# A change to a kernel

A Trainium2 kernel in Tile for eight cores. Each change is traced through the code before it is run; then its result is given, and at the end why.

## The inputs

From the reference program:

~~~python
D_MODEL = 1024
BATCH = 1
SEQ = 256
DEPTH = 2
PLE_DIM = 256
EPS = 1e-6
N_ATTN_HEADS = 8
N_BUCKETS = 32
MAX_DISTANCE = 128
SC_WIDTH = D_MODEL // 2
CONV_WIDTH = 3
SWA_HEADS = N_ATTN_HEADS
SWA_KV_HEADS = 2
SWA_HEAD_DIM = (D_MODEL // 2) // SWA_HEADS
SWA_WINDOW = 128
SWA_BLOCK = 128
SWA_Q_WIDTH = SWA_HEADS * SWA_HEAD_DIM
SWA_KV_WIDTH = SWA_KV_HEADS * SWA_HEAD_DIM
D_IN_EVEN = 3 * SC_WIDTH + SWA_Q_WIDTH + 2 * SWA_KV_WIDTH
MOBA_HEADS = N_ATTN_HEADS
MOBA_HEAD_DIM = D_MODEL // MOBA_HEADS
MOBA_BLOCK = 256
MOBA_TOPK = 3
MOBA_Q_CHUNK = 32
D_FF = ((8 * D_MODEL // 3 + 127) // 128) * 128
N_EXPERTS = 8
TOP_K = 2
D_FF_EXPERT = 7 * D_MODEL // 2
N_EVEN = (DEPTH + 1) // 2
N_ODD = DEPTH // 2
kernel_name = "hybrid_conv_swa_moba_moe_trunk"
_drawn_inputs = setup_float32
def setup_float32(seed: int = 0) -> dict:
    key = jax.random.key(0)
    ks = iter(jax.random.split(key, 40))
    f32 = jnp.float32
    def dense(shape, fan_in):
        return jax.random.normal(next(ks), shape, f32) * (fan_in ** -0.5)
    def gain(shape):
        return 1.0 + 0.05 * jax.random.normal(next(ks), shape, f32)
    return {
        "x": jax.random.normal(next(ks), (BATCH, SEQ, D_MODEL), f32),
        "p": jax.random.normal(next(ks), (DEPTH, BATCH, SEQ, PLE_DIM), f32),
        "rel_bias": 0.5 * jax.random.normal(next(ks), (N_BUCKETS, N_ATTN_HEADS), f32),
        "final_norm": gain((D_MODEL,)),
        "e_norm_mix": gain((N_EVEN, D_MODEL)),
        "e_w_in": dense((N_EVEN, D_MODEL, D_IN_EVEN), D_MODEL),
        "e_conv_w": dense((N_EVEN, CONV_WIDTH, SC_WIDTH), CONV_WIDTH),
        "e_sinks": 0.5 * jax.random.normal(next(ks), (N_EVEN, SWA_HEADS), f32),
        "e_w_out": dense((N_EVEN, SC_WIDTH + SWA_Q_WIDTH, D_MODEL), SC_WIDTH + SWA_Q_WIDTH),
        "e_norm_ffn": gain((N_EVEN, D_MODEL)),
        "e_ffn_gate": dense((N_EVEN, D_MODEL, D_FF), D_MODEL),
        "e_ffn_up": dense((N_EVEN, D_MODEL, D_FF), D_MODEL),
        "e_ffn_down": dense((N_EVEN, D_FF, D_MODEL), D_FF),
        "e_norm_ple": gain((N_EVEN, D_MODEL)),
        "e_ple_gate": dense((N_EVEN, D_MODEL, D_MODEL), D_MODEL),
        "e_ple_proj": dense((N_EVEN, PLE_DIM, D_MODEL), PLE_DIM),
        "o_norm_mix": gain((N_ODD, D_MODEL)),
        "o_w_qkv": dense((N_ODD, D_MODEL, 3 * D_MODEL), D_MODEL),
        "o_w_o": dense((N_ODD, D_MODEL, D_MODEL), D_MODEL),
        "o_norm_ffn": gain((N_ODD, D_MODEL)),
        "o_router": dense((N_ODD, D_MODEL, N_EXPERTS), D_MODEL),
        "o_exp_gate": dense((N_ODD, N_EXPERTS, D_MODEL, D_FF_EXPERT), D_MODEL),
        "o_exp_up": dense((N_ODD, N_EXPERTS, D_MODEL, D_FF_EXPERT), D_MODEL),
        "o_exp_down": dense((N_ODD, N_EXPERTS, D_FF_EXPERT, D_MODEL), D_FF_EXPERT),
        "o_norm_ple": gain((N_ODD, D_MODEL)),
        "o_ple_gate": dense((N_ODD, D_MODEL, D_MODEL), D_MODEL),
        "o_ple_proj": dense((N_ODD, PLE_DIM, D_MODEL), PLE_DIM),
    }
def setup_float32(seed=0):
    import zlib
    import numpy as np
    out = dict(_drawn_inputs(seed))
    spreads = {}
    factors = {'e_sinks': 4.742, 'o_norm_ple': 66.872, 'e_norm_ple': 3.262, 'o_norm_mix': 2.96}
    for name, (base, spread) in spreads.items():
        noise = np.random.default_rng([zlib.crc32(name.encode()), seed]).standard_normal(out[name].shape)
        drawn = base * np.exp(spread * noise) if base else spread * noise
        out[name] = jnp.asarray(drawn.astype(out[name].dtype))
    for name, factor in factors.items():
        out[name] = (out[name] * factor).astype(out[name].dtype)
    return out
def setup_inputs():
    return {k: jnp.asarray(v).astype(jnp.bfloat16) for k, v in setup_float32(0).items()}
~~~

## The kernel

This version passes the check below. Parts that the changes do not touch are left out, as marked.

~~~python
import math
import numpy as np
import concourse.bass as bass
from concourse import mybir
BF = mybir.dt.bfloat16
F32 = mybir.dt.float32
FH = mybir.dt.float16
U32 = mybir.dt.uint32
I32 = mybir.dt.int32
ACTF = mybir.ActivationFunctionType
ALU = mybir.AluOpType
AX = mybir.AxisListType
C8 = ("core_a", "core_b", "hbm")
G8 = [list(range(8))]
NEG = -1.0e30
EPS = 1e-6
def input_shard_spec():
    return {
        "e_ffn_gate": (None, None, C8),
        "e_ffn_up": (None, None, C8),
        "e_ffn_down": (None, C8, None),
        "o_w_o": (None, C8, None),
        "o_exp_gate": (None, C8, None, None),
        "o_exp_up": (None, C8, None, None),
        "o_exp_down": (None, C8, None, None),
    }
def _bucket(d):
    d = np.maximum(d, 0).astype(np.int32)
    me = 16
    sc = np.log(np.maximum(d, me).astype(np.float32) / np.float32(me)) / np.float32(math.log(128 / me))
    large = np.minimum(me + (sc * np.float32(32 - me)).astype(np.int32), 31)
    return np.where(d < me, d, large)
def _consts():
    import ml_dtypes
    x = np.arange(384)
    d = 255 - x
    oh = np.zeros((33, 768))
    for i, hi in enumerate((128, 256)):
        ok = (d >= 0) & (d < hi)
        b = np.where(ok, _bucket(d), 32)
        oh[b, i * 384 + x] = 1.0
    return oh.astype(ml_dtypes.bfloat16)
def kernel(tc, ins, outs):
    nc = tc.nc
    out = outs[0]
    CAP = 96
    oh_d = nc.inline_tensor(_consts(), name="c_oh")
    V, S, T, GP, SY = nc.vector, nc.scalar, nc.tensor, nc.gpsimd, nc.sync
    def allgather(dst, src, pat, **sizes):
        with tc.collective(replica_groups=G8, shared_outs=[dst], sems=1) as cc:
            (r,) = cc.sems
            inc = cc.remote_dma_broadcast_einops(dst, src, remote_sem=r, repeat=pat, sizes=sizes or None)
            cc.wait_inc(r, inc, acquire=[dst])
    def reduce_exchange(dst, src):
        with tc.collective(replica_groups=G8, shared_outs=[dst[:]], sems=1) as cc:
            (r,) = cc.sems
            inc = 0
            for g in range(2):
                inc += cc.remote_dma_broadcast_einops(dst[64 * g:64 * g + 64], src[:, 4 * g:4 * g + 4, :], remote_sem=r, rearrange="R (S p) m f -> S (m p) R f")
            cc.wait_inc(r, inc, acquire=[dst[:]])
    KB8 = 8192
    with tc.manual_schedule(engines={mybir.EngineType.SP, mybir.EngineType.Activation, mybir.EngineType.PE, mybir.EngineType.DVE}), tc.sbuf_pool(name="W", bufs=1) as wpool, tc.sbuf_pool(name="P", bufs=1) as pool, tc.psum_pool(name="PS", bufs=2) as psp:
        _n = [0]
        regions = {"M": [6 * KB8, 99008], "F": [99008, 118272], "E": [118272, 138752], "Q": [138752, 21 * KB8], "G": [0, 3 * KB8]}
        def wtile(shape, dt, off, name):
            _n[0] += 1
            return wpool.tile(shape, dt, name=name + str(_n[0]), offset=off)
        def ra(region, shape, dt=BF, name="e"):
            n = int(np.prod(shape[1:])) * (4 if dt == F32 else 2)
            n = (n + 31) // 32 * 32
            r = regions[region]
            assert r[0] + n <= r[1], (region, name, r, n)
            off = r[0]
            r[0] += n
            return wtile(shape, dt, off, name)
        def sb(shape, dt=BF, name=None, tag=None, bufs=1):
            _n[0] += 1
            nm = (name or "t") + str(_n[0])
            return pool.tile(shape, dt, name=nm, tag=tag or nm, bufs=bufs)
        def wk(name="wk"):
            return sb([128, 256], F32, name=name, tag="wk", bufs=3)
        def tiny(shape, dt=F32, name="ty"):
            return sb(shape, dt, name=name, tag="tiny%d%s" % (int(np.prod(shape[1:])), "h" if dt == FH else ""), bufs=8)
        def xlt(name="xl"):
            return sb([128, 256], FH, name=name, tag="xl", bufs=3)
        def xch(name, dt=FH):
            return sb([128, 8, 256], dt, name=name, tag="xch", bufs=2)
        def snd(name):
            return sb([128, 8, 256], FH, name=name, tag="snd", bufs=1)
        def hnew():
            return sb([128, 256], F32, name="h", tag="h", bufs=2)
        def psA(shape, dt=F32):
            return psp.tile(shape, dt, tag="A", bufs=4, name="psA")
        def psB(shape, dt=F32):
            return psp.tile(shape, dt, tag="B", bufs=1, name="psB")
        def psC(shape, dt=F32):
            return psp.tile(shape, dt, tag="C", bufs=2, name="psC")
        dum = sb([128, 128], name="dum")
        V.memset(dum[:], 0.0)
        dps = psp.tile([128, 512], F32, tag="D", bufs=1, name="psD")
        d0 = dum[:, 0:1]
        def warm(n, w=512):
            for _ in range(n):
                T.matmul(dps[:, 0:w], dum[:], bass.AP(tensor=d0.tensor, offset=d0.offset, ap=[list(d0.ap[0]), [0, w // 128], [1, 128]]), start=True, stop=True)
# ... lines 105 to 108 left out
        iota = pack[:, 512:768]
# ... lines 110 to 117 left out
        GP.iota(iota, pattern=[[1, 256]], base=1, channel_multiplier=0, allow_small_or_imprecise_dtypes=True)
# ... lines 119 to 122 left out
        def rmsL(h, gain, dst, mid=None):
            sq = wk()
            ss = tiny([128, 1])
            V.scalar_tensor_tensor(out=sq[:], in0=h[:], scalar=1.0, in1=h[:], op0=ALU.mult, op1=ALU.mult, accum_out=ss[:])
            ps = psC([128, 1])
            if mid is None:
                warm(3)
            T.matmul(ps[:], gm[:], ss[:], start=True, stop=True)
            if mid is None:
                warm(3)
            hg = wk()
            V.tensor_tensor(out=hg[:, 0:160], in0=h[:, 0:160], in1=gain[:, 0:160], op=ALU.mult)
            V.tensor_tensor(out=hg[:, 160:256], in0=h[:, 160:256], in1=gain[:, 160:256], op=ALU.mult)
            if mid is not None:
                mid()
            rs = tiny([128, 1])
            S.activation(out=rs[:], in_=ps[:], func=ACTF.Ln, bias=epsc[:])
            S.activation(out=rs[:], in_=rs[:], func=ACTF.Exp, scale=-0.5)
            S.activation(out=dst[:, 160:256], in_=hg[:, 160:256], func=ACTF.Copy, scale=rs[:])
            return rs, V.tensor_scalar(out=dst[:, 0:160], in0=hg[:, 0:160], scalar1=rs[:], scalar2=None, op0=ALU.mult)
        def rescale(rs):
            c16 = tiny([128, 1], FH)
            V.tensor_scalar(out=c16[:], in0=rs[:], scalar1=6.2e-5, scalar2=None, op0=ALU.max)
            V.tensor_copy(c32[:], c16[:])
            V.reciprocal(ic[:], c32[:])
            V.tensor_scalar(out=D32[:], in0=id16[:], scalar1=c32[:], scalar2=None, op0=ALU.mult)
            V.tensor_scalar(out=D16[:], in0=id16[:], scalar1=c32[:], scalar2=None, op0=ALU.mult)
        def after(n):
            for _ in range(n):
                i = V.memset(one1[:, 0:1], 1.0)
            return i
        def transL(xn, dst, vec_only=False):
            for s in range(2):
                ps = psC([128, 128], FH)
                T.transpose(ps[:], xn[:, s * 128:(s + 1) * 128], id16[:])
                i = (S.copy if s == 0 and not vec_only else V.tensor_copy)(out=dst[:, s * 128:(s + 1) * 128], in_=ps[:])
            return i
        def sumL(recv, h_old, loads=0):
            ps = psA([128, 256])
            for r in range(8):
                i = T.matmul(ps[:], ident, recv[:, r, :], start=(r == 0), stop=(r == 7))
                if r == 0 and loads:
                    issue(loads, i)
            h = hnew()
            i = V.tensor_tensor(out=h[:], in0=ps[:], in1=h_old[:], op=ALU.add)
            return h, i
        def agview(ag):
            return ag[:].rearrange("p r (s j t u) -> p s j t r u", s=2, j=4, t=2)
        def send_partial(lhs_list, rhs_list, send):
            sv = send[:].rearrange("p (j t) f -> p t j f", t=2)
            n = len(lhs_list)
            regs = [(t, hf, psA([128, 512])) for hf in range(2) for t in (1, 0)]
            for i in range(n - 1):
                for t, hf, ps in regs:
                    T.matmul(ps[:], lhs_list[i](t), rhs_list[i][:, hf * 512:(hf + 1) * 512], start=(i == 0), stop=False)
            for t, hf, ps in regs:
                T.matmul(ps[:], lhs_list[n - 1](t), rhs_list[n - 1][:, hf * 512:(hf + 1) * 512], start=(n == 1), stop=True)
                eng = V.tensor_copy if t == 1 else S.copy
                i_ = eng(out=sv[:, t, 2 * hf:2 * hf + 2, :], in_=ps[:].rearrange("p (j f) -> p j f", j=2))
            return i_
        def att_bias(H, ncol):
            L = []
            for t in (1, 0):
                lo = 128 if t == 0 else 0
                w, nk = ncol - lo, 256 - lo
                ps = psA([128, 260])
                T.matmul(ps[:, 0:w], anti, H[:, lo:ncol], start=True, stop=False)
                L.append((t, w, nk, ps))
            return L
        def att_logits(L, qT, kT):
            for t, w, nk, ps in L:
                T.matmul(ps[:, 0:nk], qT[:, t * 128:(t + 1) * 128], kT[:, 0:nk], start=False, stop=True)
            return L
        def attention(L, vtok, opart, hd, dst, mid=None, late=None):
            PT = sb([128, 3, 128], FH, name="PT", tag="PT")
# ... lines 198 to 231 left out
        def rs_of(h):
            sq = wk()
            ss = tiny([128, 1])
            V.scalar_tensor_tensor(out=sq[:], in0=h[:], scalar=1.0, in1=h[:], op0=ALU.mult, op1=ALU.mult, accum_out=ss[:])
            ps = psC([128, 1])
            T.matmul(ps[:], gm[:], ss[:], start=True, stop=True)
            rs = tiny([128, 1])
            S.activation(out=rs[:], in_=ps[:], func=ACTF.Ln, bias=epsc[:])
            S.activation(out=rs[:], in_=rs[:], func=ACTF.Exp, scale=-0.5, bias=lnh[:])
            return rs
        def hT_start(h, stop=False):
            L = []
            for s in range(2):
                ps = psA([128, 128])
                T.matmul(ps[:], h[:, s * 128:(s + 1) * 128], D32[:], start=True, stop=stop)
                L.append(ps)
            return L
        def hT_add(L, recv):
            for s in range(2):
                for r in range(8):
                    T.matmul(L[s][:], recv[:, r, s * 128:(s + 1) * 128], D16[:], start=False, stop=(r == 7))
        def hT_gain(L, n, dst):
            for s in range(2):
                b = gT[:, 8 * n + s:8 * n + s + 1]
                gv = bass.AP(tensor=b.tensor, offset=b.offset, ap=[list(b.ap[0]), [2, 4], [0, 32]])
                V.tensor_tensor(out=dst[:, s * 128:(s + 1) * 128].rearrange("p (j u) -> p j u", j=4), in0=L[s][:].rearrange("p (j u) -> p j u", j=4), in1=gv, op=ALU.mult)
        def ple(L, n, wgt, pple, h, recv=None):
            if recv is not None:
                hT_add(L, recv)
            rs = rs_of(h)
            S.preload_act_table_set("silu_and_others")
            xT = xlt()
            hT_gain(L, n, xT)
            rc = tiny([128, 1])
            V.tensor_tensor(out=rc[:], in0=rs[:], in1=ic[:], op=ALU.mult)
            ps = psA([128, 256])
            for j in range(4):
                for s in range(2):
                    for jj in range(4):
                        k = 2 * jj + s
                        T.matmul(ps[32 * j:32 * j + 32, :], xT[:, s * 128 + jj * 32:s * 128 + jj * 32 + 32], wgt[:, k, j * 256:(j + 1) * 256],
                                 start=(s == 0 and jj == 0), stop=(s == 1 and jj == 3), tile_position=(0, 32 * j))
            th = wk()
            S.activation(out=th[:], in_=ps[:], func=ACTF.Tanh, scale=rc[:])
            S.preload_act_table_set("natural_log_exp_and_others")
            g1 = wk()
            V.scalar_tensor_tensor(out=g1[:], in0=th[:], scalar=1.0, in1=pple[:], op0=ALU.add, op1=ALU.mult)
            h2 = hnew()
            i = V.tensor_tensor(out=h2[:], in0=g1[:], in1=h[:], op=ALU.add)
            return h2, i
        def gate(dma, on):
            if on is not None:
                tc.add_manual_dep(dma.ins, on.ins.name, mybir.DependencyInfo(mybir.DependencyClass.Sync, mybir.DependencyReason.DATA), reason="pace")
        def pple_load(i, pown, gpid):
            psrc = ins["p"][i, 0].rearrange("(t r u) f -> r t u f", t=2, r=8)
            GP.dma_start(out=pown[:], in_=psrc[bass.ds(gpid, 1)].squeeze(0))
        def pple_of(pown, wproj):
            ps = psC([128, 2, 32], BF)
            for k in range(2):
                T.transpose(ps[:, k, :], pown[:, k * 128:(k + 1) * 128], ident[0:32, 0:32])
            pT = sb([128, 2, 32], name="pT", tag="pT")
            V.tensor_copy(pT[:], ps[:])
            pp = psA([128, 256])
            for j in range(4):
                for k in range(2):
                    T.matmul(pp[32 * j:32 * j + 32, :], pT[:, k, :], wproj[:, k, j * 256:(j + 1) * 256], start=(k == 0), stop=(k == 1), tile_position=(0, 32 * j))
            r = sb([128, 256], F32, name="pple")
            S.activation(out=r[:], in_=pp[:], func=ACTF.Copy, scale=0.5)
            return r
        queue = []
        def issue(n, on=None):
            while n > 0 and queue:
                size, go = queue[0]
                if go.__code__.co_argcount == 0:
                    queue.pop(0)
                    n -= size
                    dma = go()
                else:
                    k = min(size, n, 4)
                    dma = go(size, k)
                    n -= k
                    queue[0] = (size - k, go)
                    if size == k:
                        queue.pop(0)
                gate(dma, on)
                on = None
        def qdma(out_, in_, size=4):
            queue.append((size, lambda: SY.dma_start(out=out_, in_=in_)))
        def qple(tile_, src):
            sv = src.rearrange("(k p) c -> p k c", p=128)
            dv = tile_[:]
            def go(left, k):
                lo = 16 - left
                if lo % 2 or k == 1:
                    c = slice((lo % 2) * 512, (lo % 2) * 512 + 512)
                    d = SY.dma_start(out=dv[:, lo // 2, c], in_=sv[:, lo // 2, c])
                    if k > 1:
                        go(left - 1, k - 1)
                    return d
                n = k // 2
                d = SY.dma_start(out=dv[:, lo // 2:lo // 2 + n, :], in_=sv[:, lo // 2:lo // 2 + n, :])
                if k % 2:
                    go(left - 2 * n, 1)
                return d
            queue.append((16, go))
        def qchunk(lst, c, unit, kind):
            def go(left, k):
                if lst[c] is None:
                    lst[c] = wtile([128, 8, 512], BF, unit * KB8, "w" + kind)
                lo = 8 - left
                if kind == "d":
                    i0 = c * 8 + lo
                    n = min(k, 28 - i0 % 28)
                    src = ins["o_exp_down"][0, 0].rearrange("(b p) d -> p b d", p=128)
                    for o, m in ((0, n), (n, k - n)):
                        if m:
                            h_, b0 = (i0 + o) // 28, (i0 + o) % 28
                            i = SY.dma_start(out=lst[c][:, lo + o:lo + o + m, :], in_=src[:, b0:b0 + m, h_ * 512:h_ * 512 + 512])
                            d = d if o else i
                    return d
                nm = "o_exp_gate" if kind == "g" else "o_exp_up"
                src = ins[nm][0, 0].rearrange("(k p) f -> p k f", p=128)[:, lo:lo + k, c * 512:(c + 1) * 512]
                return SY.dma_start(out=lst[c][:, lo:lo + k, :], in_=src)
            queue.append((8, go))
        send = snd("send")
        if True:
            S.preload_act_table_set("natural_log_exp_and_others")
            x = ra("M", [128, 2, 1024], name="x")
            xr = ins["x"][0].rearrange("(t p) d -> p t d", p=128)
            S.dma_start(out=x[:, 0, :], in_=xr[:, 0, :])
            SY.dma_start(out=x[:, 1, :], in_=xr[:, 1, :])
            gm1 = ra("M", [1, 1024], name="gm1")
            S.dma_start(out=gm1[:], in_=ins["e_norm_mix"][0:1, :])
            oh = ra("M", [33, 768], name="oh")
            S.dma_start(out=oh[:], in_=oh_d[:, :])
            pid = SY.partition_id()
            gpid = GP.partition_id()
            rb = ra("M", [33, 2], name="rb")
            V.memset(rb[:], NEG)
            SY.dma_start(out=rb[0:32, 0:1], in_=ins["rel_bias"][:, bass.ds(pid, 1)])
            gsb = ra("M", [1, 768], name="gsb")
            one1 = sb([1, 128], name="one1")
            V.memset(one1[:], 1.0)
            id16 = sb([128, 128], FH, name="id16")
            V.tensor_copy(id16[:], ident)
            for a in range(4):
                b0 = ident[32 * a:32 * a + 32, 32 * a:32 * a + 1]
                bv = bass.AP(tensor=b0.tensor, offset=b0.offset, ap=[list(b0.ap[0]), [0, 4], [1, 32]])
                V.tensor_scalar(out=gm[32 * a:32 * a + 32, :].rearrange("p (b v) -> p b v", b=4), in0=bv, scalar1=1.0 / 1024, scalar2=None, op0=ALU.mult)
            D32 = sb([128, 128], F32, name="D32")
            D16 = sb([128, 128], FH, name="D16")
# ... lines 383 to 386 left out
            for hh in range(2):
                gp_ = psA([128, 512])
                T.matmul(gp_[:], one1[:], gm1[:, hh * 512:(hh + 1) * 512], start=True, stop=True)
                gps.append(gp_)
            pgs = []
            for i in range(2):
# ... lines 393 to 406 left out
            dcw = ra("M", [64, 3, 64], name="dcw")
            x0 = ra("M", [128, 256], name="x0")
            xsrc = ins["x"][0].rearrange("(t r u) (j f) -> r j t u f", t=2, r=8, j=4)
            for j in range(4):
                GP.dma_start(out=x0[32 * j:32 * j + 32, :], in_=xsrc[bass.ds(gpid, 1), j].squeeze(0))
            g4 = ra("M", [4, 4, 256], name="g4")
            for i, nm in enumerate(("e_norm_ffn", "o_norm_mix", "o_norm_ffn")):
                GP.dma_start(out=g4[:, i, :], in_=ins[nm][0].rearrange("(j f) -> j f", j=4))
            GP.dma_start(out=g4[:, 3, :], in_=ins["final_norm"].rearrange("(j f) -> j f", j=4))
            pown0 = sb([32, 256], name="pown")
            pown1 = sb([32, 256], name="pown")
            pple_load(0, pown0, gpid)
            pple_load(1, pown1, gpid)
            g_ffn0, g_mix1 = ra("Q", [128, 256], name="gain"), ra("Q", [128, 256], name="gain")
            g_ffn1, g_fin = sb([128, 256], name="gain"), sb([128, 256], name="gain")
            g24 = ra("Q", [24, 128], name="g24")
            for i, nm in enumerate(("e_norm_ple", "o_norm_ple", "o_norm_ffn")):
                GP.dma_start(out=g24[8 * i:8 * i + 8, :], in_=ins[nm][0].rearrange("(c p) -> c p", p=128))
            gT = sb([128, 24], F32, name="gT")
            wr32 = sb([128, 8, 8], F32, name="wr32")
            wr = ra("M", [8, 1024], name="wr")
            GP.dma_start(out=wr[:], in_=ins["o_router"][0].rearrange("(c p) e -> c (p e)", c=8))
            wout = ra("M", [128, 1024], name="wout")
            for hf in range(2):
                SY.dma_start(out=wout[64 * hf:64 * hf + 64, :], in_=ins["e_w_out"][0, bass.ds(pid * 64 + 512 * hf, 64), :])
            wfg = ra("F", [128, 8, 352], name="wfg")
            wfu = ra("F", [128, 8, 352], name="wfu")
            SY.dma_start(out=wfg[:], in_=ins["e_ffn_gate"][0].rearrange("(k p) c -> p k c", p=128))
            wfd = ra("F", [128, 3, 1024], name="wfd")
            qdma(wfd[:, 0:2, :], ins["e_ffn_down"][0, 0:256, :].rearrange("(b p) d -> p b d", p=128))
            qdma(wfd[0:96, 2, :], ins["e_ffn_down"][0, 256:352, :], 2)
            wpg = ra("E", [128, 8, 1024], name="wpg")
            wpp = ra("E", [128, 2, 1024], name="wpp")
            qdma(wpp[:], ins["e_ple_proj"][0].rearrange("(k p) c -> p k c", p=128))
            qple(wpg, ins["e_ple_gate"][0])
            wqkv = ra("Q", [128, 8, 3, 128], name="wqkv")
            qsrc = ins["o_w_qkv"][0].rearrange("(k p) c -> p k c", p=128)
            for i in range(3):
                qdma(wqkv[:, :, i, :], qsrc[:, :, bass.ds(i * 1024 + pid * 128, 128)])
            wo = ra("Q", [128, 1024], name="wo")
            qdma(wo[:], ins["o_w_o"][0], 2)
            for c in range(7):
                qchunk(wg, c, 2 * c, "g")
                qchunk(wu, c, 2 * c + 1, "u")
            for c in range(7):
                qchunk(wd, c, 14 + c, "d")
            xT = ra("M", [128, 8, 256], FH, name="xT")
            xn = ra("M", [128, 2, 1024], FH, name="xn")
            rss = []
            for t in range(2):
                ss = tiny([128, 1])
                if t == 0:
                    S.activation(out=xn[:, t, :], in_=x[:, t, :], func=ACTF.Square, accum_out=ss[:])
                else:
                    V.scalar_tensor_tensor(out=xn[:, t, :], in0=x[:, t, :], scalar=1.0, in1=x[:, t, :], op0=ALU.mult, op1=ALU.mult, accum_out=ss[:])
                rs = tiny([128, 1])
                ms = tiny([128, 1])
                S.activation(out=ms[:], in_=ss[:], func=ACTF.Ln, bias=epsc[:], scale=1.0 / 1024)
                S.activation(out=rs[:], in_=ms[:], func=ACTF.Exp, scale=-0.5)
                rss.append(rs)
            warm(1)
            for t in range(2):
# ... lines 469 to 510 left out
            def conv():
                V.tensor_tensor(out=cu[:], in0=zu[0:64, :], in1=cs[:], op=ALU.mult)
                V.tensor_copy(out=vt[:], in_=zv[:])
                yc = psA([64, 256])
                for i in range(3):
                    d = i
                    T.matmul(yc[:, d:256], dcw[:, 2 - i, :], cu[:, 0:256 - d], start=(i == 0), stop=(i == 2))
                return yc
            def conv_out(yc):
                V.tensor_tensor(out=mixT[0:64, :], in0=yc[:], in1=bs[:], op=ALU.mult)
            attention(Lg, vt, 64, 64, mixT, mid=conv, late=conv_out)
            si = send_partial([lambda t: mixT[:, t * 128:(t + 1) * 128]], [wout], send)
            issue(5, si)
            recv = xch("recv")
            reduce_exchange(recv, send)
            gains = (g_ffn0, g_mix1, g_ffn1, g_fin)
            def gain(i):
                ps = psA([128, 256])
                T.matmul(ps[:], sel4[:], g4[:, i, :], start=True, stop=True)
                (S.copy if i % 2 else V.tensor_copy)(out=gains[i][:], in_=ps[:])
            gain(0)
            warm(6)
            h, hi = sumL(recv, x0, 7)
            xl = xlt()
            rs, _ = rmsL(h, g_ffn0, xl)
            xlT = xlt()
            ti = transL(xl, xlT)
            issue(28, after(7))
            rescale(rs)
            gps_ = psC([128, 24], BF)
            T.transpose(gps_[:], g24[:], ident[0:24, 0:24])
            wps = psC([128, 8, 8], BF)
# ... lines 543 to 554 left out
            for b in range(3):
                m = 128 if b < 2 else 96
                ps = (psA if b < 2 else psB)([128, 2, 256])
                for g, w in ((0, wfg), (1, wfu)):
                    for k in range(8):
                        T.matmul(ps[0:m, g, :], w[:, k, b * 128:b * 128 + m], av[:, k % 2, k // 2], start=(k == 0), stop=(k == 7))
                th = wk()
                S.activation(out=th[0:m], in_=ps[0:m, 0, :], func=ACTF.Silu)
                ai = V.tensor_tensor(out=act[0:m, b, :], in0=th[0:m], in1=ps[0:m, 1, :], op=ALU.mult)
            S.preload_act_table_set("natural_log_exp_and_others")
            mk = lambda b, m: (lambda t: act[0:m, b, t * 128:(t + 1) * 128])
            send2 = snd("send2")
            si = send_partial([mk(0, 128), mk(1, 128), mk(2, 96)], [wfd[:, 0, :], wfd[:, 1, :], wfd[0:96, 2, :]], send2)
            issue(5, si)
            warm(7)
            recv2 = xch("recv2")
            reduce_exchange(recv2, send2)
            pple0 = pple_of(pown0, wpp)
            hL = hT_start(h)
            h, hi = sumL(recv2, h, 18)
            h, hi = ple(hL, 0, wpg, pple0, h, recv2)
            xl = xlt()
            rs, _ = rmsL(h, g_mix1, xl)
            xlT = xlt()
            ti = transL(xl, xlT)
            issue(22, after(7))
            rescale(rs)
# ... lines 582 to 604 left out
            def vtrans():
                for t in range(2):
                    T.transpose(pvt[:, t, :], vT[:, t * 128:(t + 1) * 128], id16[:])
                V.tensor_copy(out=vt[:], in_=pvt[:])
# ... lines 609 to 619 left out
        if True:
            xl = xlt()
            pl_ = psC([32, 8])
            def route():
                x32 = wk()
                hT_gain(hL, 2, x32)
                for k in range(8):
                    o = (k % 2) * 128 + (k // 2) * 32
                    T.matmul(pl_[:], x32[:, o:o + 32], wr32[:, k, :], start=(k == 0), stop=(k == 7))
            rs, ni = rmsL(h, g_ffn1, xl, mid=route)
            rc = tiny([128, 1])
            V.tensor_tensor(out=rc[:], in0=rs[:], in1=ic[:], op=ALU.mult)
            xa = xch("xa")
            gc = sb([128, 2], F32, name="gc")
            with tc.collective(replica_groups=G8, shared_outs=[xa[:], gc[:]], sems=2) as cc:
                inc0 = cc.remote_dma_broadcast_einops(xa[:], xl[:], remote_sem=cc.sems[0], repeat="R (m p) f -> S (R p) m f", sizes={"p": 16})
                top = sb([32, 8], F32, name="top")
                V.max(out=top[:], in_=pl_[:])
                gap = tiny([32, 1])
                V.tensor_tensor(out=gap[:], in0=top[:, 1:2], in1=top[:, 0:1], op=ALU.subtract)
                e21 = sb([32, 1], F32, name="e21")
                S.activation(out=e21[:], in_=gap[:], func=ACTF.Exp, scale=rc[0:32])
                idx = sb([32, 8], U32, name="idx")
                V.max_index(out=idx[:], in_max=top[:], in_values=pl_[:])
                idf = sb([32, 2], F32, name="idf")
                V.tensor_scalar(out=idf[:], in0=idx[:, 0:2], scalar1=1.0, scalar2=None, op0=ALU.add)
                den = sb([32, 1], F32, name="den")
                V.tensor_scalar(out=den[:], in0=e21[:], scalar1=1.0, scalar2=None, op0=ALU.add)
                ga = sb([32, 8], F32, name="ga")
                V.tensor_scalar(out=ga[:], in0=iota[0:32, 0:8], scalar1=idf[:, 0:1], scalar2=None, op0=ALU.is_equal)
                gb = sb([32, 8], F32, name="gb")
                V.tensor_scalar(out=gb[:], in0=iota[0:32, 0:8], scalar1=idf[:, 1:2], scalar2=e21[:], op0=ALU.is_equal, op1=ALU.mult)
                gw = sb([32, 1], F32, name="gw")
                V.reciprocal(gw[:], den[:])
                gab = sb([32, 8], F32, name="gab")
                gti = V.tensor_tensor(out=gab[:], in0=ga[:], in1=gb[:], op=ALU.add)
                gt = sb([32, 8], F32, name="gt")
                V.tensor_scalar(out=gt[:], in0=gab[:], scalar1=gw[:], scalar2=None, op0=ALU.mult)
                warm(11)
                issue(1000, gti)
                rescale(rs)
                inc1 = cc.remote_dma_broadcast_einops(gc[:], gt[:], remote_sem=cc.sems[1], rearrange="R (t p) S -> S (R p) t", sizes={"t": 2})
                cc.wait_inc(cc.sems[0], inc0, acquire=[xa[:]])
                cc.wait_inc(cc.sems[1], inc1, acquire=[gc[:]])
            S.preload_act_table_set("silu_and_others")
            maskb = sb([128, 2], name="maskb")
            V.tensor_scalar(out=maskb[:], in0=gc[:], scalar1=0.0, scalar2=None, op0=ALU.is_gt)
            pp = psC([128, 2])
            T.matmul(pp[:], upper, maskb[:], start=True, stop=False)
            T.matmul(pp[:, 1:2], ones, maskb[:, 0:1], start=False, stop=True)
            pcnt = psC([128, 1])
            for t in range(2):
# ... lines 672 to 674 left out
            pos = sb([128, 2], F32, name="pos")
            V.tensor_copy(pos[:], pp[:])
            warm(3)
            xe2 = sb([128, 8, 64], FH, name="xe2")
# ... lines 679 to 694 left out
            def scatter_sel():
                for t in range(2):
                    V.tensor_scalar(out=selg[:, t, :], in0=iota[:, 0:CAP], scalar1=pos[:, t:t + 1], scalar2=gc[:, t:t + 1], op0=ALU.is_equal, op1=ALU.mult)
                pst = psC([128, 2, 128], FH)
                for t in range(2):
                    T.transpose(pst[0:CAP, t, :], selg[:, t, :], id16[:])
                V.tensor_copy(sgT[0:CAP], pst[0:CAP])
            actm = sb([128, 28, CAP], FH, name="actm", tag="actm")
            for b in range(14):
# ... lines 704 to 708 left out
                        for k in range(8):
                            T.matmul(pz[:, i, :], w[f0 // 512][:, k, f0 % 512:f0 % 512 + 128], xe[:, k, :], start=(k == 0), stop=(k == 7))
                th = sb([128, 2, CAP], F32, name="thm", tag="wk", bufs=3)
                S.activation(out=th[:], in_=pg[:], func=ACTF.Silu)
                if b == 3:
                    scatter_sel()
                V.tensor_tensor(out=actm[:, b * 2:b * 2 + 2, :], in0=th[:], in1=pu[:], op=ALU.mult)
            wpp = ra("G", [128, 2, 1024], name="wpp")
            wpg = ra("G", [128, 8, 1024], name="wpg")
            qdma(wpp[:], ins["o_ple_proj"][0].rearrange("(k p) c -> p k c", p=128))
            qple(wpg, ins["o_ple_gate"][0])
            issue(12)
            ysb = ra("G", [128, 1024], FH, name="ysb")
            yT = ra("G", [128, 8, CAP], FH, name="yT")
            send4 = snd("send4")
            recv4 = xch("recv4")
            sv4 = send4[:].rearrange("p (j t) f -> p t j f", t=2)
            def y_turn(g, yps):
                (V.tensor_copy if g else S.copy)(out=yT[:, 4 * g:4 * g + 4, :], in_=yps[:])
            def y_trans(g):
                pty = psC([128, 4, 128], FH)
                for m in range(4):
                    T.transpose(pty[0:CAP, m, :], yT[:, g * 4 + m, :], id16[:])
                pf = pty[0:CAP].rearrange("p m f -> p (m f)")
                o = g * 512
                V.tensor_copy(out=ysb[0:CAP, o:o + 256], in_=pf[:, 0:256])
                S.copy(out=ysb[0:CAP, o + 256:o + 512], in_=pf[:, 256:512])
            def y_scatter(g):
                o = g * 512
                for t in (1, 0):
                    ps = psA([128, 512])
                    T.matmul(ps[:], sgT[0:CAP, t, :], ysb[0:CAP, o:o + 512], start=True, stop=True)
                    i_ = (V.tensor_copy if t == 1 else S.copy)(out=sv4[:, t, 2 * g:2 * g + 2, :], in_=ps[:].rearrange("p (j f) -> p j f", j=2))
                return i_
            with tc.collective(replica_groups=G8, shared_outs=[recv4[:], ovs[:]], sems=2) as cc:
                inc = 0
                incf = cc.remote_dma_broadcast_einops(ovs[:], ovf[:], remote_sem=cc.sems[1], repeat="R p f -> S p (R f)")
                for g in range(2):
                    yps = psA([128, 4, CAP])
                    for b in range(28):
                        if g == 1 and b == 3:
                            y_trans(0)
                        if g == 1 and b == 7:
                            y_scatter(0)
                            inc += cc.remote_dma_broadcast_einops(recv4[0:64], send4[:, 0:4, :], remote_sem=cc.sems[0], rearrange="R (S p) m f -> S (m p) R f")
                        i = g * 28 + b
                        for m in range(4):
                            T.matmul(yps[:, m, :], wd[i // 8][:, i % 8, m * 128:(m + 1) * 128], actm[:, b, :], start=(b == 0 and m == 0), stop=(b == 27 and m == 3))
                    y_turn(g, yps)
                y_trans(1)
                warm(1)
                si = y_scatter(1)
                S.preload_act_table_set("natural_log_exp_and_others")
                issue(100, si)
                inc += cc.remote_dma_broadcast_einops(recv4[64:128], send4[:, 4:8, :], remote_sem=cc.sems[0], rearrange="R (S p) m f -> S (m p) R f")
                cc.wait_inc(cc.sems[0], inc, acquire=[recv4[:]])
                cc.wait_inc(cc.sems[1], incf, acquire=[ovs[:]])
            warm(7)
            pple1 = pple_of(pown1, wpp)
            hL = hT_start(h)
            hm, hi = sumL(recv4, h)
            fin = sb([128, 28 * CAP], BF, name="fin", tag="actm")
            fin = fin[:, 0:2048].rearrange("p (m f) -> p m f", m=8)
            def finish(L, wpg, recv=None):
                h, hi = ple(L, 1, wpg, pple1, hm, recv)
                xl = sb([128, 256], BF, name="xfin", tag="xl", bufs=3)
                rmsL(h, g_fin, xl)
                with tc.collective(replica_groups=G8, shared_outs=[fin], sems=2) as cc:
                    for g in range(2):
                        inc = cc.remote_dma_broadcast_einops(fin[:, 4 * g:4 * g + 4, :], xl[64 * g:64 * g + 64, :], remote_sem=cc.sems[g], repeat="R (m p) f -> S (R p) m f", sizes={"p": 16})
                    for g in range(2):
                        cc.wait_inc(cc.sems[g], inc, acquire=[fin[:, 4 * g:4 * g + 4, :]])
            def spill():
                lost = [None, None, None]
                for i, (nm, c) in enumerate((("o_exp_gate", 0), ("o_exp_up", 0), ("o_exp_gate", 1))):
                    lost[i] = wtile([128, 8, 512], BF, i * KB8, "wl")
                    SY.dma_start(out=lost[i][:], in_=ins[nm][0, 0].rearrange("(k p) f -> p k f", p=128)[:, :, c * 512:(c + 1) * 512])
                lg, lu = [lost[0], lost[2]] + wg[2:], [lost[1]] + wu[1:]
                V.memset(send4[:], 0.0)
                cuts = [(CAP, 64), (CAP + 64, 64), (CAP + 128, 128 - CAP)]
                xs = [xe[:, :, 0:64], xe2[:], xe[:, :, 64:192 - CAP]]
                px = [tiny([128, 2]) for _ in cuts]
                for (o, n), x_, p_ in zip(cuts, xs, px):
                    V.tensor_scalar(out=p_[:], in0=pos[:], scalar1=float(-o), scalar2=None, op0=ALU.add)
                    for t in range(2):
                        V.tensor_scalar(out=sel[:, t, 0:n], in0=iota[:, 0:n], scalar1=p_[:, t:t + 1], scalar2=mask[:, t:t + 1], op0=ALU.is_equal, op1=ALU.mult)
                    for k in range(8):
                        ps = psA([128, 64])
                        for t in range(2):
                            T.matmul(ps[:, 0:n], xa[:, (k // 2) * 2 + t, (k % 2) * 128:(k % 2) * 128 + 128], sel[:, t, 0:n], start=(t == 0), stop=(t == 1))
                        V.tensor_copy(x_[:, k, :], ps[:, 0:n])
                act2 = xch("act2")
                for (o, n), x_, p_ in zip(cuts, xs, px):
                    sgx = sb([128, 3, 128], FH, name="sgx", tag="PT")
                    psx = psC([128, 2, 128], FH)
                    for t in range(2):
                        V.tensor_scalar(out=selg[:, t, 0:n], in0=iota[:, 0:n], scalar1=p_[:, t:t + 1], scalar2=gc[:, t:t + 1], op0=ALU.is_equal, op1=ALU.mult)
                        T.transpose(psx[0:n, t, :], selg[:, t, 0:n], id16[:])
                    V.tensor_copy(sgx[0:n, 0:2, :], psx[0:n])
                    ax = act2[:].rearrange("p a b -> p (a b)")[:, 0:28 * n].rearrange("p (b c) -> p b c", c=n)
                    for f in range(28):
                        pgu = psA([128, 2, 64])
                        for g, w in ((0, lg), (1, lu)):
                            for k in range(8):
                                T.matmul(pgu[:, g, 0:n], w[f // 4][:, k, (f % 4) * 128:(f % 4) * 128 + 128], x_[:, k, :], start=(k == 0), stop=(k == 7))
                        thx = sb([128, 64], F32, name="thx", tag="wk", bufs=3)
                        S.activation(out=thx[:, 0:n], in_=pgu[:, 0, 0:n], func=ACTF.Silu)
                        V.tensor_tensor(out=ax[:, f, :], in0=thx[:, 0:n], in1=pgu[:, 1, 0:n], op=ALU.mult)
                    for g in range(2):
                        ps = psA([128, 512])
                        for b in range(28):
                            i = g * 28 + b
                            T.matmul(ps[0:n, :], ax[:, b, :], wd[i // 8][:, i % 8, :], start=(b == 0), stop=(b == 27))
                        yx = sb([128, 512], FH, name="yx", tag="wk", bufs=3)
                        V.tensor_copy(yx[0:n, :], ps[0:n, :])
                        for t in range(2):
                            ps2 = psA([128, 512])
                            T.matmul(ps2[:], sgx[0:n, t, :], yx[0:n, :], start=True, stop=True)
                            d = sv4[:, t, 2 * g:2 * g + 2, :]
                            V.tensor_tensor(out=d, in0=ps2[:].rearrange("p (j f) -> p j f", j=2), in1=d, op=ALU.add)
                recv5 = xch("recv5")
                reduce_exchange(recv5, send4)
                ps = psA([128, 256])
                for r in range(8):
                    T.matmul(ps[:], ident, recv5[:, r, :], start=(r == 0), stop=(r == 7))
                V.tensor_tensor(out=hm[:], in0=ps[:], in1=hm[:], op=ALU.add)
                wpg2 = wtile([128, 8, 1024], BF, KB8, "wpg")
                SY.dma_start(out=wpg2[:], in_=ins["o_ple_gate"][0].rearrange("(k p) c -> p k c", p=128))
                finish(hT_start(hm, True), wpg2)
            finish(hL, wpg, recv4)
            flag = sb([1, 1], I32, name="flag")
            V.tensor_reduce(out=flag[:], in_=ovs[:], axis=AX.X, op=ALU.max)
            over = nc.values_load(flag[0:1, 0:1], min_val=0, max_val=1)
            with tc.If(over > 0):
                spill()
            ov = out[0].rearrange("(t p) (j f) -> p j t f", t=2, j=4)
            for g in range(2):
                for t in range(2):
                    SY.dma_start(out=ov[:, 2 * g:2 * g + 2, t, :], in_=fin[:, 4 * g:4 * g + 4, :].rearrange("p (j t) f -> p j t f", t=2)[:, :, t, :])
~~~

## The check

Each version is built for the chip and then run in the instruction-level simulator with its race detector on. The run must end, and the outputs must be finite and agree with the reference within bounds. A version can fail by a data race, a semaphore race, a deadlock, NaN or inf, wrong values, a read of memory that it has not written, or a refusal by the build. The simulator fills memory that was never written with NaN and refuses most reads of bytes that still belong to an earlier tile. Tile gives a tile its slot at its first write; tiles of one tag take their slots in the order in which the code first writes them, while other ready work may be reordered; a deadlock over slots is found when the kernel is built. The race detector takes semaphore waits and drains, with what follows from them, as order. Queue order serves between TensorE's matmuls and transposes, except in the row-tile case below; on another engine it does not order a compute instruction's write after an earlier compute instruction's read, whatever the distance. It also counts as data races, when nothing orders them, two engines on one PSUM bank and 32-partition quadrant, reads included; two matmuls from different row tiles of one tiling mode into one bank and quadrant; and two Pool instructions in which different Q7 cores both read or both write the same 16 partitions, the cores being counted from each operand's start partition. A wait on an engine's compute instruction covers its earlier compute instructions. Most reads of SBUF or PSUM bytes last written under another tensor's name are refused, padding included.

## Change 1, to the kernel above

~~~diff
--- before.py
+++ after.py
@@ -255,7 +255,7 @@
                 b = gT[:, 8 * n + s:8 * n + s + 1]
                 gv = bass.AP(tensor=b.tensor, offset=b.offset, ap=[list(b.ap[0]), [2, 4], [0, 32]])
                 V.tensor_tensor(out=dst[:, s * 128:(s + 1) * 128].rearrange("p (j u) -> p j u", j=4), in0=L[s][:].rearrange("p (j u) -> p j u", j=4), in1=gv, op=ALU.mult)
-        def ple(L, n, wgt, pple, h, recv=None):
+        def ple(L, n, wgt, pple, h, recv=None, late=None):
             if recv is not None:
                 hT_add(L, recv)
             rs = rs_of(h)
@@ -271,6 +271,8 @@
                         k = 2 * jj + s
                         T.matmul(ps[32 * j:32 * j + 32, :], xT[:, s * 128 + jj * 32:s * 128 + jj * 32 + 32], wgt[:, k, j * 256:(j + 1) * 256],
                                  start=(s == 0 and jj == 0), stop=(s == 1 and jj == 3), tile_position=(0, 32 * j))
+            if late is not None:
+                pple = late()
             th = wk()
             S.activation(out=th[:], in_=ps[:], func=ACTF.Tanh, scale=rc[:])
             S.preload_act_table_set("natural_log_exp_and_others")
@@ -285,38 +287,42 @@
         def pple_load(i, pown, gpid):
             psrc = ins["p"][i, 0].rearrange("(t r u) f -> r t u f", t=2, r=8)
             GP.dma_start(out=pown[:], in_=psrc[bass.ds(gpid, 1)].squeeze(0))
-        def pple_of(pown, wproj):
+        def pple_t(pown):
             ps = psC([128, 2, 32], BF)
             for k in range(2):
                 T.transpose(ps[:, k, :], pown[:, k * 128:(k + 1) * 128], ident[0:32, 0:32])
             pT = sb([128, 2, 32], name="pT", tag="pT")
-            V.tensor_copy(pT[:], ps[:])
+            V.tensor_scalar(out=pT[:], in0=ps[:], scalar1=0.5, scalar2=None, op0=ALU.mult)
+            return pT
+        def pple_mm(pT, wproj):
             pp = psA([128, 256])
             for j in range(4):
                 for k in range(2):
                     T.matmul(pp[32 * j:32 * j + 32, :], pT[:, k, :], wproj[:, k, j * 256:(j + 1) * 256], start=(k == 0), stop=(k == 1), tile_position=(0, 32 * j))
+            return pp
+        def pple_keep(pp):
             r = sb([128, 256], F32, name="pple")
-            S.activation(out=r[:], in_=pp[:], func=ACTF.Copy, scale=0.5)
+            S.copy(out=r[:], in_=pp[:])
             return r
         queue = []
         def issue(n, on=None):
             while n > 0 and queue:
-                size, go = queue[0]
+                size, go, most = queue[0]
                 if go.__code__.co_argcount == 0:
                     queue.pop(0)
                     n -= size
                     dma = go()
                 else:
-                    k = min(size, n, 4)
+                    k = min(size, n, most)
                     dma = go(size, k)
                     n -= k
-                    queue[0] = (size - k, go)
+                    queue[0] = (size - k, go, most)
                     if size == k:
                         queue.pop(0)
                 gate(dma, on)
                 on = None
         def qdma(out_, in_, size=4):
-            queue.append((size, lambda: SY.dma_start(out=out_, in_=in_)))
+            queue.append((size, lambda: SY.dma_start(out=out_, in_=in_), size))
         def qple(tile_, src):
             sv = src.rearrange("(k p) c -> p k c", p=128)
             dv = tile_[:]
@@ -333,7 +339,7 @@
                 if k % 2:
                     go(left - 2 * n, 1)
                 return d
-            queue.append((16, go))
+            queue.append((16, go, 4))
         def qchunk(lst, c, unit, kind):
             def go(left, k):
                 if lst[c] is None:
@@ -352,7 +358,11 @@
                 nm = "o_exp_gate" if kind == "g" else "o_exp_up"
                 src = ins[nm][0, 0].rearrange("(k p) f -> p k f", p=128)[:, lo:lo + k, c * 512:(c + 1) * 512]
                 return SY.dma_start(out=lst[c][:, lo:lo + k, :], in_=src)
-            queue.append((8, go))
+            if kind == "d" and c == 6:
+                queue.append((4, lambda left, k: go(left + 4, k), 4))
+                queue.append((4, go, 1))
+            else:
+                queue.append((8, go, 4))
         send = snd("send")
         if True:
             S.preload_act_table_set("natural_log_exp_and_others")
@@ -364,6 +374,10 @@
             S.dma_start(out=gm1[:], in_=ins["e_norm_mix"][0:1, :])
             oh = ra("M", [33, 768], name="oh")
             S.dma_start(out=oh[:], in_=oh_d[:, :])
+            wfg = ra("F", [128, 8, 352], name="wfg")
+            wfu = ra("F", [128, 8, 352], name="wfu")
+            fgs = ins["e_ffn_gate"][0].rearrange("(k p) c -> p k c", p=128)
+            SY.dma_start(out=wfg[:, 0:2], in_=fgs[:, 0:2])
             pid = SY.partition_id()
             gpid = GP.partition_id()
             rb = ra("M", [33, 2], name="rb")
@@ -429,9 +443,7 @@
             wout = ra("M", [128, 1024], name="wout")
             for hf in range(2):
                 SY.dma_start(out=wout[64 * hf:64 * hf + 64, :], in_=ins["e_w_out"][0, bass.ds(pid * 64 + 512 * hf, 64), :])
-            wfg = ra("F", [128, 8, 352], name="wfg")
-            wfu = ra("F", [128, 8, 352], name="wfu")
-            SY.dma_start(out=wfg[:], in_=ins["e_ffn_gate"][0].rearrange("(k p) c -> p k c", p=128))
+            SY.dma_start(out=wfg[:, 2:8], in_=fgs[:, 2:8])
             wfd = ra("F", [128, 3, 1024], name="wfd")
             qdma(wfd[:, 0:2, :], ins["e_ffn_down"][0, 0:256, :].rearrange("(b p) d -> p b d", p=128))
             qdma(wfd[0:96, 2, :], ins["e_ffn_down"][0, 256:352, :], 2)
@@ -442,7 +454,8 @@
             wqkv = ra("Q", [128, 8, 3, 128], name="wqkv")
             qsrc = ins["o_w_qkv"][0].rearrange("(k p) c -> p k c", p=128)
             for i in range(3):
-                qdma(wqkv[:, :, i, :], qsrc[:, :, bass.ds(i * 1024 + pid * 128, 128)])
+                for k in range(0, 8, 2):
+                    qdma(wqkv[:, k:k + 2, i, :], qsrc[:, k:k + 2, bass.ds(i * 1024 + pid * 128, 128)], 1)
             wo = ra("Q", [128, 1024], name="wo")
             qdma(wo[:], ins["o_w_o"][0], 2)
             for c in range(7):
@@ -530,7 +543,7 @@
                 (S.copy if i % 2 else V.tensor_copy)(out=gains[i][:], in_=ps[:])
             gain(0)
             warm(6)
-            h, hi = sumL(recv, x0, 7)
+            h, hi = sumL(recv, x0, 9)
             xl = xlt()
             rs, _ = rmsL(h, g_ffn0, xl)
             xlT = xlt()
@@ -569,7 +582,7 @@
             warm(7)
             recv2 = xch("recv2")
             reduce_exchange(recv2, send2)
-            pple0 = pple_of(pown0, wpp)
+            pple0 = pple_keep(pple_mm(pple_t(pown0), wpp))
             hL = hT_start(h)
             h, hi = sumL(recv2, h, 18)
             h, hi = ple(hL, 0, wpg, pple0, h, recv2)
@@ -648,11 +661,11 @@
                 ga = sb([32, 8], F32, name="ga")
                 V.tensor_scalar(out=ga[:], in0=iota[0:32, 0:8], scalar1=idf[:, 0:1], scalar2=None, op0=ALU.is_equal)
                 gb = sb([32, 8], F32, name="gb")
-                V.tensor_scalar(out=gb[:], in0=iota[0:32, 0:8], scalar1=idf[:, 1:2], scalar2=e21[:], op0=ALU.is_equal, op1=ALU.mult)
+                gti = V.tensor_scalar(out=gb[:], in0=iota[0:32, 0:8], scalar1=idf[:, 1:2], scalar2=e21[:], op0=ALU.is_equal, op1=ALU.mult)
                 gw = sb([32, 1], F32, name="gw")
                 V.reciprocal(gw[:], den[:])
                 gab = sb([32, 8], F32, name="gab")
-                gti = V.tensor_tensor(out=gab[:], in0=ga[:], in1=gb[:], op=ALU.add)
+                V.tensor_tensor(out=gab[:], in0=ga[:], in1=gb[:], op=ALU.add)
                 gt = sb([32, 8], F32, name="gt")
                 V.tensor_scalar(out=gt[:], in0=gab[:], scalar1=gw[:], scalar2=None, op0=ALU.mult)
                 warm(11)
@@ -715,8 +728,8 @@
                 V.tensor_tensor(out=actm[:, b * 2:b * 2 + 2, :], in0=th[:], in1=pu[:], op=ALU.mult)
             wpp = ra("G", [128, 2, 1024], name="wpp")
             wpg = ra("G", [128, 8, 1024], name="wpg")
+            qple(wpg, ins["o_ple_gate"][0])
             qdma(wpp[:], ins["o_ple_proj"][0].rearrange("(k p) c -> p k c", p=128))
-            qple(wpg, ins["o_ple_gate"][0])
             issue(12)
             ysb = ra("G", [128, 1024], FH, name="ysb")
             yT = ra("G", [128, 8, CAP], FH, name="yT")
@@ -764,20 +777,20 @@
                 cc.wait_inc(cc.sems[0], inc, acquire=[recv4[:]])
                 cc.wait_inc(cc.sems[1], incf, acquire=[ovs[:]])
             warm(7)
-            pple1 = pple_of(pown1, wpp)
+            pT1 = pple_t(pown1)
             hL = hT_start(h)
             hm, hi = sumL(recv4, h)
             fin = sb([128, 28 * CAP], BF, name="fin", tag="actm")
             fin = fin[:, 0:2048].rearrange("p (m f) -> p m f", m=8)
             def finish(L, wpg, recv=None):
-                h, hi = ple(L, 1, wpg, pple1, hm, recv)
+                h, hi = ple(L, 1, wpg, None, hm, recv, late=lambda: pple_mm(pT1, wpp))
                 xl = sb([128, 256], BF, name="xfin", tag="xl", bufs=3)
                 rmsL(h, g_fin, xl)
-                with tc.collective(replica_groups=G8, shared_outs=[fin], sems=2) as cc:
-                    for g in range(2):
-                        inc = cc.remote_dma_broadcast_einops(fin[:, 4 * g:4 * g + 4, :], xl[64 * g:64 * g + 64, :], remote_sem=cc.sems[g], repeat="R (m p) f -> S (R p) m f", sizes={"p": 16})
-                    for g in range(2):
-                        cc.wait_inc(cc.sems[g], inc, acquire=[fin[:, 4 * g:4 * g + 4, :]])
+                with tc.collective(replica_groups=G8, shared_outs=[fin], sems=4) as cc:
+                    for g in range(4):
+                        inc = cc.remote_dma_broadcast_einops(fin[:, 2 * g:2 * g + 2, :], xl[32 * g:32 * g + 32, :], remote_sem=cc.sems[g], repeat="R (m p) f -> S (R p) m f", sizes={"p": 16})
+                    for g in range(4):
+                        cc.wait_inc(cc.sems[g], inc, acquire=[fin[:, 2 * g:2 * g + 2, :]])
             def spill():
                 lost = [None, None, None]
                 for i, (nm, c) in enumerate((("o_exp_gate", 0), ("o_exp_up", 0), ("o_exp_gate", 1))):
@@ -842,6 +855,5 @@
             with tc.If(over > 0):
                 spill()
             ov = out[0].rearrange("(t p) (j f) -> p j t f", t=2, j=4)
-            for g in range(2):
-                for t in range(2):
-                    SY.dma_start(out=ov[:, 2 * g:2 * g + 2, t, :], in_=fin[:, 4 * g:4 * g + 4, :].rearrange("p (j t) f -> p j t f", t=2)[:, :, t, :])
+            for g in range(4):
+                SY.dma_start(out=ov[:, g], in_=fin[:, 2 * g:2 * g + 2, :])
~~~

### Trace

1. Hunks in order.
 - `ple` gains `late`, which returns `pple` after the gate matmuls.
 - `pple_of` splits into `pple_t` (psC, tag pT, the 0.5 now on VectorE), `pple_mm` (psA) and `pple_keep` (SBUF copy).
 - Queue entries become triples (size, go, most).
 - `qchunk` cuts the last `d` chunk into 4 + 4 rows, the second half one row per DMA.
 - wfg and wfu are allocated earlier; wfg loads in two DMAs.
 - wqkv loads in twelve size-1 DMAs.
 - `sumL(recv, x0, 9)` replaces 7.
 - Layer 0 uses the split functions, one after the other.
 - `gti` moves to the `gb` instruction.
 - The second wpg is queued before the second wpp.
 - `pT1` is made early; `finish` runs `pple_mm(pT1, wpp)` late; the final gather uses four semaphores.
 - The output uses four DMAs.

2. Are the triples consistent? The three append sites (`qdma`, `qple`, `qchunk`) all add a third field, and `issue` unpacks three. The `qdma` lambda has zero arguments and takes the first branch. `lambda left, k: go(left + 4, k)` has two arguments. All entries match `size, go, most = queue[0]`.

3. Does the cut `d` chunk c=6 cover rows 0 to 7? First entry: left 4 becomes 8, so lo = 0, k = 4, i0 = 48, 48 % 28 = 20, n = min(4, 8) = 4: blocks 20..23 of half 1. Second entry: left 4, 3, 2, 1 gives lo 4, 5, 6, 7 and i0 = 52..55, blocks 24..27, with n = 1 each and the second piece m = 0. `lst[c]` is made once, by the first entry. Every row is loaded once.

4. Does the new pacing break `qple` for the first wpg? Counting the printed calls alone, `issue(5)` takes wfd 4 and 2. Counting the printed calls alone, `issue(9)` takes wpp 4, then wpg k=4 (lo 0, rows 0-1) and k=1 (lo 4, row 2 columns 0:512), leaving 11. Counting the printed calls alone, `issue(28)`: k=4 at lo 5 writes row 2's second half, then `go(10, 3)` row 3, then `go(8, 1)` the first half of row 4. Left 7, lo 9: second half of row 4, row 5, first half of row 6. Left 3, lo 13: second half of row 6, row 7. All 16 halves are written. Counting the printed calls alone, of the 28 units, 17 remain: wqkv 12, wo 2, wg[0] 3.

5. Do the two extra units reach region M too soon? Counting the printed calls alone, wg[0] gets 3, then `issue(5, si)` gives 5 (complete); 18 gives wu[0] 8, wg[1] 8, wu[1] 2; 22 gives wu[1] 6, wg[2] 8, wu[2] 8. On the printed calls alone, that ends exactly at the end of unit 5, byte 6 * 8192 = 49152, where M begins. Any `issue` in the omitted lines cannot be judged from the print.

6. wqkv: for each i, k = 0, 2, 4, 6 covers 8 blocks, and sizes still add to 12. `out_` and `in_` are bound per call, so the loop variables do not leak. wfg: 0:2 and 2:8 cover 8 blocks, and the order of `ra("F")` stays wfg, wfu, wfd, so offsets stay. Both closed.

7. Are the new operands legal? `pple_t` reads bf16 PSUM on VectorE and writes SBUF. In `ple`, `scalar_tensor_tensor` now has th in SBUF and pple in PSUM. The Trainium skill's PSUM page allows a VectorE instruction one tensor input from PSUM, and this has exactly one. Multiplication by 0.5 is exact in bf16 here, so values stay.

8. PSUM tag A, four slots: in `finish`, hL holds two until `hT_gain`, the gate `ps` one, `pp` one; `sumL`'s bank is released after hm. Four suffice. The VectorE read of `pp` follows the matmuls through the tile dependency.

9. Final gather: g = 0..3, `xl[32 * g:32 * g + 32]` with p = 16 gives m = 2, into `fin[:, 2g:2g+2]`. Each semaphore has one broadcast and one wait, all with equal inc. Output: m = 2j + t, so `fin[:, 2g:2g+2]` is j = g, t = 0, 1, matching `ov[:, g]`. Closed.

10. `gti` at `gb` only releases the first DMA of `issue(1000, gti)` a few VectorE instructions earlier; buffer reuse still waits on tile accesses.

11. Queue swap in G: wpp at bytes 0..4096, wpg at 4096..20480, ysb 20480..22528, yT 22528..24064. `issue(12)` loads wpg halves 0..11; `issue(100, si)` loads the remaining 4 and then wpp. Both are written before `finish(hL, wpg, recv4)` reads them.

12. Who reads wpp last? `finish` is called twice: `finish(hL, wpg, recv4)` and, inside `spill`, `finish(hT_start(hm, True), wpg2)`. Each call passes `late=lambda: pple_mm(pT1, wpp)`. Before, pple1 was an SBUF tile of its own, computed once, so the second call read no wpp. Now the spill call reads wpp again.

13. Are wpp's bytes still wpp's in the spill? Its first act is `lost[i] = wtile([128, 8, 512], BF, i * KB8, "wl")`, i = 0: bytes 0..8192, fully covering wpp's 0..4096. lost[0] is loaded by `SY.dma_start(out=lost[i][:], ...)`. The gate weight has a replacement, `wpg2 = wtile(..., KB8, "wpg")`; wpp has none.

14. What follows? lost[0]'s first write must have wpp released, and wpp's release depends on all its accessors, including the matmuls at the end of `spill`. Those matmuls come on the TensorE queue after the matmuls reading `lg[0]`, which is lost[0], and these need the load. The cycle is: load of lost[0] → release of wpp → late `pple_mm` → expert matmuls → load of lost[0].

15. Does the branch value matter? `with tc.If(over > 0): spill()` traces the body at build whatever `over` is at run time, so the cycle stands in the built graph. Were the overlap instead accepted, the spill branch would read bytes last written under "wl", but only if taken.

16. Weighing: items 2 to 11 close. The spill's late read of wpp is the fault and is certain at build; a deadlock over space between wpp and lost[0] is the forecast, with a refused stale read as the second choice.

Verdict before the run: it deadlocks (chance of passing: 5 in 100).

### Result

The version deadlocked.

~~~text
concourse.bass_interp.DeadlockException: Deadlock detected!
Tile wl215_2044 (needed by I-2045, InstDMACopy from kernel.py::798) is waiting for a slot of tag 'offset=0 bytes=8192 bufs=1 align_bytes=32' of pool 'W' (bufs=1); live tiles on the bytes of that tag's free slots: wpp192_1616.
If tiles on the same bytes must be live at the same time, give one of them other bytes, for example with offset= or a larger ring window.
Core 0, ins I-2047, InstDMACopy from kernel.py::798 deadlocked waiting for instruction I-2045, InstDMACopy from kernel.py::798 to start in instruction I-2047
Core 0, ins I-2049, InstDMACopy from kernel.py::798 deadlocked waiting for instruction I-2047, InstDMACopy from kernel.py::798 to start in instruction I-2049
Core 0, ins I-2168, InstMatmult from kernel.py::826 deadlocked waiting for instruction I-2045, InstDMACopy from kernel.py::798 to complete in instruction I-2168
Core 0, ins I-2169, InstMatmult from kernel.py::826 deadlocked waiting for instruction I-2045, InstDMACopy from kernel.py::798 to complete in instruction I-2169
Core 0, ins I-2169, InstMatmult from kernel.py::826 deadlocked waiting for instruction I-2168, InstMatmult from kernel.py::826 to start in instruction I-2169
Core 0, ins I-2170, InstMatmult from kernel.py::826 deadlocked waiting for instruction I-2169, InstMatmult from kernel.py::826 to start in instruction I-2170
Core 0, ins I-2172, InstMatmult from kernel.py::826 deadlocked waiting for instruction I-2045, InstDMACopy from /opt
~~~

## Trying a fix

Steps 12 to 14 found it: wl215_2044, first written by the load I-2045, needs bytes 0..8191 while wpp192_1616 is live; matmul I-2168 waits for I-2045. The message is cut before it shows the late reader. The spill needs its own projection weights, as wpg2 already supplies its gate.

~~~diff
--- before.py
+++ after.py
@@ -783,6 +783,6 @@
             fin = sb([128, 28 * CAP], BF, name="fin", tag="actm")
             fin = fin[:, 0:2048].rearrange("p (m f) -> p m f", m=8)
-            def finish(L, wpg, recv=None):
-                h, hi = ple(L, 1, wpg, None, hm, recv, late=lambda: pple_mm(pT1, wpp))
+            def finish(L, wpg, wpj, recv=None):
+                h, hi = ple(L, 1, wpg, None, hm, recv, late=lambda: pple_mm(pT1, wpj))
                 xl = sb([128, 256], BF, name="xfin", tag="xl", bufs=3)
                 rmsL(h, g_fin, xl)
@@ -848,6 +848,8 @@
                 wpg2 = wtile([128, 8, 1024], BF, KB8, "wpg")
                 SY.dma_start(out=wpg2[:], in_=ins["o_ple_gate"][0].rearrange("(k p) c -> p k c", p=128))
-                finish(hT_start(hm, True), wpg2)
-            finish(hL, wpg, recv4)
+                wpp2 = wtile([128, 2, 1024], BF, 0, "wpp")
+                SY.dma_start(out=wpp2[:], in_=ins["o_ple_proj"][0].rearrange("(k p) c -> p k c", p=128))
+                finish(hT_start(hm, True), wpg2, wpp2)
+            finish(hL, wpg, wpp, recv4)
             flag = sb([1, 1], I32, name="flag")
             V.tensor_reduce(out=flag[:], in_=ovs[:], axis=AX.X, op=ALU.max)
~~~

The first wpp is now last read in the first finish, so lost[0] can take its bytes. wpp2 fills bytes 0..4095 after the expert matmuls release lost[0], and wpg2 starts at 8192, so the two do not meet. pT1 keeps its slot, and no later tile has tag pT. Tag A holds two hL tiles, the gate and the projection: four. The remaining risk is a fault in the four-semaphore gather or in left-out lines that the deadlock hid. Chance of passing: 89 in 100.

The patched version passed the check.

The run confirms that a private `wpp2` removes the cycle and that the rest of change 1 passes with it; the patched version was not run on a chip. The patch cures the fault and keeps every part of the change. What it adds is one more load of the projection weights in a taken spill; the repeated projection matmuls come from change 1 itself, which put them inside `finish`. The result does not say whether that branch ran, so the values of the reload are not shown separately.

## Why change 1 failed

The deciding rule is that Tile releases a tile only after all its accessors, in whatever block they are traced. Of overlapping tiles placed by offset, the first writes stay in program order, each waiting for the last use of the tiles written earlier on its bytes. In the original kernel `pple1 = pple_of(pown1, wpp)` ran once, before the spill, into an SBUF tile of its own, so both calls of `finish` read that copy and neither read `wpp`.

On a chip. The build stops while the instructions are being ordered, so no program exists and nothing reaches a chip.

The trace in hindsight. The forecast was right, and for the right cause. Steps 12 to 14 decided it. The result settles step 16's remaining choice: the overlap is not accepted as a stale read but stops the build.

Step 2 has a wrong count. It says "The three append sites"; the new code has five `queue.append` calls, one in `qdma`, one in `qple` and three in `qchunk`. All five carry three fields, so its conclusion stands.

Step 16 says that items 2 to 11 close, but step 5 leaves open any `issue` call in the left-out lines. The print alone does not close that point; the patched version passed with the pacing unchanged.

To carry over. When an operation on a weight at a fixed offset is moved into a helper, count every call of that helper, those inside a conditional block included, and check that no call reads the weight after another tile has to take its bytes.
